# A change to a kernel

A Trainium2 kernel in raw Bass. Each change is traced through the code before it is run; then its result is given, and at the end why.

## The inputs

From the reference program:

~~~python
D_MODEL = 2048
BATCH = 1
SEQ = 256
DEPTH = 2
N_MIXERS = 3
EPS = 1e-6
Q_BLOCK = 128
MLSTM_HEADS = 8
MLSTM_DV = D_MODEL // MLSTM_HEADS
MLSTM_DQK = MLSTM_DV // 2
MLSTM_CHUNK = 128
MLSTM_CONV = 3
MLSTM_QK_CH = 2 * MLSTM_HEADS * MLSTM_DQK
MLSTM_COLS = MLSTM_QK_CH + 2 * MLSTM_HEADS * MLSTM_DV + 4 * MLSTM_HEADS
MLA_HEADS = D_MODEL // 128
MLA_NOPE = 128
MLA_ROPE = 64
MLA_DV = 128
MLA_KV_RANK = 512
ROPE_BASE = 10000.0
MLA_COLS = MLA_HEADS * (MLA_NOPE + MLA_ROPE) + MLA_KV_RANK + MLA_ROPE
DIL_GROUPS = ((128, 1), (512, 4), (2048, 16))
DIL_HEADS = D_MODEL // 256
DIL_DH = 128
DIL_COLS = len(DIL_GROUPS) * 3 * DIL_HEADS * DIL_DH
N_EXPERTS = 16
N_GROUPS = 4
EXPERTS_PER_GROUP = N_EXPERTS // N_GROUPS
TOP_K = 2
D_EXPERT = D_MODEL // 4
kernel_name = "hybrid_mlstm_mla_dilated_moe_encoder"
~~~

The reference program's inputs, by name, type and shape:

~~~text
x: float32 [1, 256, 2048]
norm_mix: float32 [2, 2048]
norm_ffn: float32 [2, 2048]
a_w_in: float32 [1, 2048, 6176]
a_conv_w: float32 [1, 3, 2048]
a_gate_b: float32 [1, 32]
a_out_norm: float32 [1, 2048]
a_w_out: float32 [1, 2048, 2048]
b_w_in: float32 [1, 2048, 3648]
b_kv_norm: float32 [1, 512]
b_w_ukv: float32 [1, 512, 4096]
b_q_norm: float32 [1, 192]
b_k_norm: float32 [1, 192]
b_w_out: float32 [1, 2048, 2048]
c_w_in: float32 [0, 2048, 9216]
c_q_norm: float32 [0, 3, 128]
c_k_norm: float32 [0, 3, 128]
c_w_out: float32 [0, 1024, 2048]
router_w: float32 [2048, 16]
router_b: float32 [16]
moe_w_gate: float32 [2, 16, 2048, 512]
moe_w_up: float32 [2, 16, 2048, 512]
moe_w_down: float32 [2, 16, 512, 2048]
~~~

## The kernel

This version passes the check below. Parts that the changes do not touch are left out, as marked.

~~~python
import concourse.bass as bass
from concourse import mybir
from contextlib import ExitStack
P = 128
D = 2048
SEQ = 256
NT = SEQ // P
DC = D // P
EPS = 1e-6
UNIT_K = 4
UNIT_C = 512
RING = 8
# ... lines 13 to 27 left out
N_EXP = 16
# ... lines 29 to 84 left out
    return expert(u) and (k in singles or k >= PAIRS * PAIR_UNITS - HALVES)
def places():
    slots, turns, held = [], [], [0] * EARLY
    def seat(k):
        return k if k < WIDE - ONCE else k + ONCE if k < WIDE else (k - ONCE) % WIDE
    for u in range(U_ALL):
        if u < U_MOE0:
            s = u % RING
        elif u < U_CKV:
            s = seat(u - U_MOE0)
        elif u < U_MOE1:
            s = (u - U_CKV) % RING
        else:
            k = seat(u - U_MOE1)
            s = (k + U_MOE1 - U_CKV) % RING if k < RING else k
        if not expert(u) or s % 2 == 0 or split(u):
            held[s] += 1
        slots.append(s)
        turns.append(held[s])
    return slots, turns
PLACE, TURN = places()
S_CKV = U_MOE0
S_PAIRS = S_CKV + 4
S_BOUT = S_PAIRS + 5 * (HEADS_B // 2)
S_ALL = S_BOUT + 16
ROW = 40
NORMS = ("n0", "n2")
TURNS = ("h", "n2")
N2_BANKS = (4, 6, 2, 0)
FINAL_BANKS = (2, 0, 2, 0)
OVER_PE = (("gathered", 4 * OVER_PAIRS + 4), ("a_turned", OVER_PAIRS), ("sel_turned", OVER_PAIRS), ("y_done", 3 * OVER_PAIRS),
           ("scattered", 8 * OVER_PAIRS))
OVER_ACT = (("sig", OVER_PAIRS), ("at_ready", OVER_PAIRS), ("y_ready", 4 * OVER_PAIRS))
OVER_DVE = (("sel_ready", OVER_PAIRS + 1), ("xg_ready", 4 * OVER_PAIRS + 4), ("a_ready", 2 * OVER_PAIRS),
            ("sct_ready", OVER_PAIRS), ("x_added", 8 * OVER_PAIRS), ("y_low", 4 * OVER_PAIRS))
def pair_turn(l, i):
    return LAYER_PAIRS * l + i + (OVER_PAIRS if i >= MIDDLE else 0)
def gather_turn(l, i):
    return LAYER_GATHERS * l + i + (OVER_PAIRS + 1 if i >= MIDDLE else 0)
OUT_BANKS = (((6, 7), (0, 1), (2, 3), (0, 1)), ((6, 7), (4, 5), (1, 3), (0, 2)))
HEAD_ORDER = ((0, 0), (0, 1), (0, 2), (1, 0), (1, 1), (1, 2), (0, 3), (1, 3),
              (2, 0), (2, 1), (2, 2), (2, 3), (3, 0), (3, 1), (3, 2), (3, 3))
OUT_ORDER = ((0, 0), (0, 1), (0, 2), (1, 0), (1, 1), (1, 2), (2, 0), (2, 1),
             (0, 3), (1, 3), (2, 2), (2, 3), (3, 0), (3, 1), (3, 2), (3, 3))
N_PAIR = HEADS_B // 2
FIRST_BANKS = (0, 1, 4, 5, 6, 7, 4, 5)
class Chain:
    def __init__(self, eng, sem, base=0):
        self.eng, self.sem, self.base, self.n = eng, sem, base, 0
    def __call__(self, ins):
        self.n += 1
        ins.then_inc(self.sem, 1)
        self.eng.wait_ge(self.sem, self.base + self.n)
def trunk(nc, w, out):
    f32 = mybir.dt.float32
    i32 = mybir.dt.int32
    ALU = mybir.AluOpType
    ACT = mybir.ActivationFunctionType
    AX = mybir.AxisListType
    ds = bass.ds
    ctx = ExitStack()
    with ctx:
        def sb(name, shape, dt=f32):
            return ctx.enter_context(nc.sbuf_tensor(name, shape, dt))
        sems = {}
        def sem(name):
            if name not in sems:
                sems[name] = ctx.enter_context(nc.semaphore(name))
            return sems[name]
        f32r = mybir.dt.float32r
        start = (nc.sbuf_base + 63) // 64 * 64
        top = [start]
        def at(name, offset, shape, dt=f32):
            return nc.alloc_sbuf_tensor_at(name, shape, dt, offset=offset)
        def sb(name, shape, dt=f32):
            n = 4
            for d in shape[1:]:
                n *= d
            offset, top[0] = top[0], top[0] + (n + 31) // 32 * 32
            assert top[0] <= nc.sbuf_usable_end, (name, top[0])
            return at(name, offset, shape, dt)
        X = sb("X", [P, NT, D])
        XN = sb("XN", [P, NT, D])
# ... lines 168 to 173 stand in the diff
        WIDE_DOUBLE = at("WIDED", over_at - 2 * UNIT_K * UNIT_C * 4, [P, 2, UNIT_K, UNIT_C])
        DOUBLE = {}
        ring, LO = [], []
        for s in range(RING):
            here = top[0]
            if s % 2 == 0:
                DOUBLE[s] = at(f"DOUBLE{s}", here, [P, 2, UNIT_K, UNIT_C])
            ring.append(sb(f"ring{s}", [P, UNIT_K, UNIT_C]))
            LO.append(at(f"LO{s}", here, [P, UNIT_K, UNIT_C], f32r))
        DOUBLE[RING + 2], DOUBLE[RING + 4], DOUBLE[RING + 6] = OVER_DOUBLE[1], WIDE_DOUBLE, OVER_DOUBLE[0]
        CON = sb("CON", [P, C_ALL])
        VEC = sb("VEC", [P, V_ALL])
        RW = sb("RW", [P, DC, N_EXP])
        VFF = sb("VFF", [P, 2, DC])
        RB = sb("RB", [P, N_EXP])
        SSQ = sb("SSQ", [P, 8])
        FLAG = sb("FLAG", [P, 2], i32)
        SM = sb("SM", [P, 2, 8])
        SMA = sb("SMA", [P, 2, NT * HEADS_A])
        MPB = sb("MPB", [P, NT])
        ONES_R = sb("ONES_R", [64, P], f32r)
        RSB = sb("RSB", [P, SEQ])
        GBC = sb("GBC", [P, 2])
        RST = sb("RST", [P, NT])
        SSB = sb("SSB", [P, NT, D // UNIT_C])
        TRI_R, ONE_R = (sb(f"{n}_R", [P, P], f32r) for n in ("TRI", "ONE"))
        PS = ctx.enter_context(nc.psum_tensor("PS", [P, 8, 512], f32))
        IDENT = CON[:, C_ID:C_ID + P]
        TRI = CON[:, C_TRI:C_TRI + P]
        ONES = CON[:, C_ONE:C_ONE + P]
        AREA_W = 13760
        area_at = top[0]
        AREA = sb("AREA", [P, AREA_W])
        WGP = [at(f"WG_{n}", area_at + 4 * a, [P, DC, P], f32r) for n, a in (("hi", 4096), ("lo", 6144))]
        WKRP = [at(f"WKR_{n}", area_at + 4 * a, [P, DC, ROPE], f32r) for n, a in (("hi", 10680), ("lo", 11704))]
        CKH = at("CKH", area_at + 4 * 11704, [P, RC, SEQ], f32r)
        CKL = at("CKL", area_at + 4 * 12728, [P, RC, SEQ], f32r)
        def carve(whole, limit, sizes):
            at_, views = 0, {}
            for name, shape in sizes:
                n = 1
                for s in shape:
                    n *= s
                v = whole[:, at_:at_ + n]
                if len(shape) == 2:
                    v = v.rearrange("p (a b) -> p a b", a=shape[0])
                if len(shape) == 3:
                    v = v.rearrange("p (a b c) -> p a b c", a=shape[0], b=shape[1])
                views[name] = v
                at_ += n
            assert at_ <= limit, at_
            return views
        XNF = XN[:, :, :].rearrange("p t d -> p (t d)")
        a_ = carve(AREA, AREA_W, [
            ("QKT", (DC, SEQ)), ("VA", (NT, HEADS_A, VW)), ("R", (SEQ,)), ("COLT", (8, ROW)), ("MP", (8,)),
            ("RSEL", (2, 2 * SEQ)), ("KW", (2, P)), ("CS", (2, VW)), ("Z", (2, SEQ)),
            ("NS", (4, VW)), ("DEN", (8,)), ("DT", (2, SEQ)), ("OGS", (NT, UNIT_C))])
        a_["WG"] = a_["RSEL"][:, 0, :].rearrange("p (c n) -> p c n", c=DC)
        a_["T"] = a_["OGS"]
        HTH = at("HTH", area_at, [P, DC, SEQ], f32r)
        HTL = at("HTL", area_at + 4 * DC * SEQ, [P, NT, HEADS_A // 2, 2 * VW], f32r)
        RS = [at(f"RS_{n}", area_at + 4 * (8808 + SEQ * 2 * n), [P, 2 * SEQ], f32r) for n in range(2)]
        XT0 = at("XT0", over_at, [P, DC, SEQ])
        a_.update(carve(XNF, 2 * D, [
            ("PAD", (2, SEQ + 2)), ("CT", (2, SEQ)), ("SGC", (2, SEQ)), ("LI", (SEQ,)),
            ("LF", (SEQ,)), ("T1", (SEQ,)), ("T2", (SEQ,)), ("B", (SEQ,)), ("RQ", (4, SEQ))]))
        b_ = carve(AREA, 11704, [
            ("OT", (DC, SEQ)), ("KVP", (2 * NT, UNIT_C)), ("QP", (NT, PAIR_Q)), ("QG", (DQ_B,)), ("KG", (DQ_B,)),
            ("KR", (NT, ROPE)), ("KRT", (NT, ROPE)), ("KRR", (NT, ROPE)), ("SS", (8,)), ("RT", (8,)), ("RN", (8,)),
            ("HB", (3072,))])
        b_.update(carve(AREA, DC * SEQ, [("CKV", (NT, RANK)), ("FREE", (DC, ROPE)), ("T", (2, 512)), ("JUNK", (RANK,))]))
        b_["WKR"] = AREA[:, 9656:10680].rearrange("p (c n) -> p c n", c=DC)
        b_["T4"] = AREA[:, 4608:6656].rearrange("p (a b) -> p a b", a=4)
        KRX = AREA[0:ROPE, 7424:7680]
        XNT = XNF.rearrange("p (n a b) -> p n a b", n=8, a=4)
        DIAG = a_["R"].rearrange("p (t c) -> p t c", t=NT)
        SQUARES = [AREA[:, UNIT_C * n:UNIT_C * (n + 1)] for n in range(1, 8)] + [a_["OGS"][:, 0, :]]
        FILL = a_["DT"].rearrange("p a b -> p (a b)")
        def gate_types(v, y):
            return v.rearrange("p c (y d h) -> p c y d h", y=2, d=2)[:, :, y, :, 0:HEADS_A]
        HB = [XNF[:, 0:3072], b_["HB"]]
        SQ = XNF[:, 3072:4096]
        m_ = carve(AREA, 9104, [
            ("XT", (DC, SEQ)), ("SEL", (2, P)), ("SELG", (2, P)), ("XG", (DC, P)), ("SIG", (F,)), ("A", (F,)),
# ... lines 258 to 261 left out
        DOUBLE[RING] = at(f"DOUBLE{RING}", area_at + 4 * 9664, [P, 2, UNIT_K, UNIT_C])
        DOUBLE[WIDE] = at(f"DOUBLE{WIDE}", area_at, [P, 2, UNIT_K, UNIT_C])
        YH, YL = (at(f"Y_{n}", area_at + 4 * a, [P, 4, UNIT_C], f32r) for n, a in (("hi", 0), ("lo", 2048)))
        SCT = at("SCT", area_at + 4 * 9392, [P, SEQ], f32r)
        MK = at("MK", area_at + 4 * 9104, [P, NT, N_EXP], f32r)
# ... lines 267 to 274 left out
        def hb(p, at, shape):
# ... lines 276 to 278 left out
            v = HB[p][:, at:at + n]
# ... lines 280 to 293 left out
        def vec(at, n=1):
            return VEC[:, ds(at, n)]
        def vec4(at):
            return VEC[:, at:at + 4].unsqueeze(2).broadcast_to([P, 4, P])
        def ps4(bank):
            return PS[:, bank, :].rearrange("p (a b) -> p a b", a=4)
        def unit_arrived(eng, u):
            eng.wait_ge(sem(f"unit_loaded_{PLACE[u]}"), 16 * TURN[u])
# ... lines 302 to 305 left out
        def in_double(u):
            return DOUBLE[PLACE[u] // 2 * 2][:, PLACE[u] % 2, :, :]
        def gate_rows(layer):
            return (w[n][layer].rearrange("e (q p k) f -> e q p (k f)", p=P, k=2 * UNIT_K)
# ... lines 310 to 312 left out
        def half(v, k):
            return v[:, UNIT_K * UNIT_C * k:UNIT_K * UNIT_C * (k + 1)]
# ... lines 315 to 328 left out
        def _(sp):
            used = sem("unit_used")
            def unit(u, src, i=0):
                if U_CKV <= u < U_CKV + RING:
                    sp.wait_ge(used, U_MOE0 + in_turn(u - U_MOE0 - WIDE + ONCE) + 1)
                elif u >= RING:
                    sp.wait_ge(used, u - RING + 1 + 8 * i)
                slot = ring[PLACE[u]]
                sp.dma_start(flat(slot) if len(src.shape) == 2 else slot[:, :, 0:src.shape[-1]], src)\
                    .then_inc(sem(f"unit_loaded_{PLACE[u]}"), 16)
# ... lines 339 to 356 left out
            def k_view(m):
                return m.rearrange("(q k p) c -> q p k c", p=P, k=UNIT_K)
            def experts(layer, base):
                wg, wu = gate_rows(layer)
                wd = down_rows(layer)
                def room(k, units):
                    last = max(in_turn(before_in_slot(k + n)) for n in range(units))
                    sp.wait_ge(used, base + last + 1)
                def double(u, src):
                    sp.dma_start(flat4(DOUBLE[PLACE[u]]), src).then_inc(sem(f"unit_loaded_{PLACE[u]}"), 16)
                def single(u, src):
                    sp.dma_start(in_double(u).rearrange("p k c -> p (k c)"), half(src, u % 2))\
                        .then_inc(sem(f"unit_loaded_{PLACE[u]}"), 16)
# ... lines 370 to 374 left out
                if layer == 0:
                    sp.wait_ge(used, U_AOUT)
# ... lines 377 to 382 left out
                for k in (0, 2, 4):
                    sp.wait_ge(used, base + k - RING + 2)
# ... lines 385 to 388 left out
                sp.wait_ge(used, base - 1)
                early_half(6)
                early_half(10)
                sp.wait_ge(used, base)
# ... lines 393 to 442 left out
            sp.wait_ge(used, U_CKV - WIDE + RING + ONCE + 2)
# ... lines 444 to 469 left out
        def _(pool):
            pool.dma_start(VFF[:, :, :].rearrange("p l (q k) -> p l q k", k=2 * UNIT_K),
                           w["norm_ffn"].rearrange("l (q p k) -> p l q k", p=P, k=2 * UNIT_K)).then_inc(sem("gains_loaded"), 16)
# ... lines 473 to 475 left out
            for g in range(4):
                pool.wait_ge(sem("x0_hi"), NT * g + 1)
                o = (slice(None), slice(4 * g, 4 * g + 4), slice(0, P))
                pool.tensor_tensor(XTL[o], XNT[:, NT * g, :, :], XTH[o], ALU.subtract).then_inc(sem("x0_low"), 1)
# ... lines 480 to 484 left out
            for l in range(2):
                if l:
                    for n in range(8):
# ... lines 488 to 490 left out
                        pool.tensor_tensor(XTL[o], b_["T4"][:, n % 4, :].rearrange("p (a b) -> p a b", a=4), XTH[o],
                                           ALU.subtract).then_inc(sem("xt_ready"), 1)
                    for g in range(4):
                        pool.wait_ge(sem("ot_hi"), g + 1)
                        pool.tensor_tensor(XTL[:, 4 * g:4 * g + 4, :], b_["OT"][:, 4 * g:4 * g + 4, :],
                                           XTH[:, 4 * g:4 * g + 4, :], ALU.subtract).then_inc(sem("ot_ready"), 1)
# ... lines 497 to 513 left out
        def _(pe):
            used = sem("unit_used")
# ... lines 516 to 524 left out
            def token_unit(s, banks, lhs, k0, first, last, by_block=False, tokens=None, weights_first=False):
                n = width(s)
                high, low = HI[s % 2], LO[PLACE[stream(s)]]
                passes = [(0, high, "hi"), (1, high, "tokens"), (0, low, "weights")]
# ... lines 529 to 532 left out
                    pe.wait_ge(sem(tokens[0]), tokens[2])
                for blocks in ([0], [1]) if by_block else ([0, 1],):
                    for p, (part, weights, what) in enumerate(passes):
                        if what == "tokens" and tokens:
                            pe.wait_ge(sem(tokens[1]), tokens[2])
                        if what == "weights":
                            pe.wait_ge(sem("lo_ready"), s + 1)
                        for kk in range(UNIT_K):
                            for t in blocks:
                                mm = pe.matmul(PS[:, banks[t], 0:n], lhs(k0 + kk, t)[part], weights[:, kk, 0:n],
                                               start=first and kk == 0 and p == 0, stop=last and kk == UNIT_K - 1 and p == 2)
                    if by_block and blocks == [0]:
                        mm.then_inc(sem("first_block"), 1)
                mm.then_inc(used, 1)
            def XTP(k, t):
                return XTH[:, k, t * P:(t + 1) * P], XTL[:, k, t * P:(t + 1) * P]
            def HTP(k, t):
                g, kk = divmod(k, 4)
                return HTH[:, 2 * g + kk // 2 + 8 * (kk % 2), t * P:(t + 1) * P], HTL[:, t, g, kk * P:(kk + 1) * P]
            def CKT(k, t):
                return CKH[:, k, t * P:(t + 1) * P], CKL[:, k, t * P:(t + 1) * P]
            def router_side(l, free, before):
                def turn(b):
                    for t in range(NT):
                        pe.wait_ge(sem(free), before + 2 * b + t + 1)
                        for k in range(4):
                            c = 4 * b + k
                            last = pe.transpose(PS[:, 4 + t, k * P:(k + 1) * P], X[:, t, c * P:(c + 1) * P], IDENT)
                        last.then_inc(sem("x_turned"), 1)
                def logits(b):
                    pe.wait_ge(sem("x_columns"), 8 * l + 2 * b + NT)
                    for g in range(4):
                        c = 4 * b + g
                        two = RW[:, c:c + 2, :] if g < 3 else RW[:, c - 1:c + 1, :]
                        mm = pe.matmul(PS[32 * g:32 * g + 32, 6, 0:SEQ], two.rearrange("p c e -> p (c e)"),
                                       XTF[l][:, c, :], start=(b == 0), stop=(b == 3))
                        if b == 3:
                            mm.then_inc(sem("logit_parts"), 1)
                def logit_sums():
                    pe.wait_ge(sem("parts_copied"), l + 1)
                    for t in range(NT):
                        last = pe.matmul(PS[:, 7, N_EXP * t:N_EXP * (t + 1)], PART[:, t * P:(t + 1) * P],
                                         CON[:, C_SUM:C_SUM + N_EXP], start=True, stop=True)
                    last.then_inc(sem("logits"), 1)
                return turn, logits, logit_sums
            def chunks(tag, n):
                return "xt_hi", "xt_ready", 8 * TURNS.index(tag) + NT * (n + 1)
            def fill(*columns):
                for n in columns:
                    pe.matmul(PS[:, 3, 0:n], FILL[:, 0:P], FILL[:, 0:n], start=True, stop=True)
            def turn_first(n):
                g, t = divmod(n, NT)
                if t == 0 and g < 3:
                    pe.wait_ge(sem(f"x_loaded_{g}"), 16)
                if n >= 6:
                    pe.wait_ge(sem("x0_tmp"), n - 3)
                for k in range(4):
                    c = 4 * g + k
                    last = pe.transpose(PS[:, FIRST_BANKS[n], k * P:(k + 1) * P], X[:, t, c * P:(c + 1) * P], IDENT)
                last.then_inc(sem("x0_turned"), 1)
            pe.wait_ge(sem("vec_ready"), 1)
            fill(512, 512)
            pe.wait_ge(sem("consts_loaded"), 32)
            pe.transpose(PS[:, 2, 0:32], ROWS3[:, :], IDENT[0:32, 0:32]).then_inc(sem("vectors_turned"), 1)
            for n in range(2):
                turn_first(n)
            fill(512)
            for n in range(2, 4):
                turn_first(n)
            def spread_roots():
                pe.wait_ge(sem("vec_ready"), 4)
                pe.wait_ge(sem("diag_ready"), 1)
                for t in range(NT):
                    last = pe.matmul(PS[:, 7, t * P:(t + 1) * P], FILL[:, 0:P], DIAG[:, t, :], start=True, stop=True)
                last.then_inc(sem("roots_spread"), 1)
            for b in range(4):
                for n in range(4):
                    u = U_QK + 4 * b + n
                    pe.wait_ge(sem("hi_ready"), u + 1)
                    if b == 0:
# ... lines 613 to 640 stand in the diff
            def v_block(b):
                if b < 2:
                    pe.wait_ge(sem("qk_free"), 10 + 2 * b)
                else:
                    pe.wait_ge(sem("v_free"), 2 * (b - 1))
                for n in range(4):
                    token_unit(U_V + 4 * b + n, (2 * (b % 2), 2 * (b % 2) + 1), XTP, UNIT_K * n, n == 0, n == 3)
            v_block(0)
            pe.wait_ge(sem("few_lo"), 1)
            pe.wait_ge(sem("qk_free"), 16)
            for k in range(DC):
                last = three(PS[:, 6, 0:SEQ], [v[:, k, :] for v in WGP], (XTH[:, k, :], XTL[:, k, :]), k == 0, k == DC - 1)
            last.then_inc(sem("gate_rows"), 1)
            v_block(1)
            v_block(2)
            pe.wait_ge(sem("scans_done"), 1)
            pe.wait_ge(sem("rows_ready_act"), 3)
            for n in range(8):
                c, q = divmod(n, 4)
                last = pe.transpose(PS[:, 7, n * ROW:(n + 1) * ROW], a_["RQ"][0:ROW, q, c * P:(c + 1) * P],
                                    IDENT[0:ROW, 0:ROW])
            last.then_inc(sem("cols_turned"), 1)
            v_block(3)
            VA, QKT = a_["VA"], a_["QKT"]
            for h in range(HEADS_A):
                def o_unit(n):
                    u = U_O + 2 * h + n
                    if n == 0 and h % 2 == 0:
                        pe.wait_ge(sem("o_free"), h + 2)
                    q = (2 * h + n) % 4
                    token_unit(u, (6, 7), XTP, UNIT_K * q, q == 0, q == 3)
                q_t = [QKT[:, h, c * P:(c + 1) * P] for c in range(2)]
                k_t = [QKT[:, 8 + h, c * P:(c + 1) * P] for c in range(2)]
                pe.wait_ge(sem("r_staged"), h + 1)
                if h % 2 and h > 1:
                    pe.wait_ge(sem("xt_tmp"), h - 1)
                for n in range(2):
                    last = pe.matmul(PS[:, 1, :], ONES_R[0:ROW, :], RS[n][0:ROW, :], start=(n == 0), stop=(n == 1))
                last.then_inc(sem("r_spread"), 1)
                if h:
                    pe.wait_ge(sem("intra_ready"), 4 * h)
                else:
                    pe.wait_ge(sem("v_free"), 2 * (D // UNIT_C))
                for c in range(2):
                    last = pe.transpose(PS[:, 2, c * P:(c + 1) * P], k_t[c], IDENT)
                last.then_inc(sem("k_turned"), 1)
                for c in range(2):
                    last = pe.matmul(PS[:, 0, c * P:(c + 1) * P], k_t[c], q_t[c], start=True, stop=True)
                last.then_inc(sem("scores_a"), 1)
                o_unit(0)
                if h:
                    pe.wait_ge(sem("inter_read"), h)
                pe.wait_ge(sem("kw_ready"), h + 1)
                for d in range(2):
                    last = pe.matmul(PS[:, 3 + d, 0:DV_A + 1], a_["KW"][:, d, :], VA[:, d, h, 0:DV_A + 1],
                                     start=True, stop=True)
                last.then_inc(sem("state_done"), 1)
                o_unit(1)
                pe.wait_ge(sem("state_ready"), h + 1)
                for d in range(2):
                    last = pe.matmul(PS[:, 3 + d, 0:DV_A + 1], q_t[1 - d], a_["CS"][:, d, 0:DV_A + 1],
                                     start=True, stop=True)
                last.then_inc(sem("inter_done"), 1)
                pe.wait_ge(sem("dt_ready"), h + 1)
                if h % 2 == 0 and h:
                    for t in range(NT):
                        pe.wait_ge(sem("xn_ready"), h - 1 + t)
                        turn_tokens(XN, h // 2 - 1, t, 1 - t)
                for j in range(4):
                    d, c = divmod(j, 2)
                    if j >= 2:
                        pe.wait_ge(sem("intra_ready"), 4 * h + j - 1)
                    pe.matmul(PS[:, (5, 2)[j % 2], 0:DV_A + 1], a_["DT"][:, d, c * P:(c + 1) * P],
                              VA[:, c, h, 0:DV_A + 1], start=True, stop=True).then_inc(sem("intra_done"), 1)
            def head_unit(k):
                b, n = HEAD_ORDER[k]
                token_unit(U_AOUT + k, OUT_BANKS[0][b], HTP, UNIT_K * n, n == 0, n == 3, k == 15, chunks("h", n))
            turn, logits, logit_sums = router_side(0, "aout_free", 0)
            pe.wait_ge(sem("router_loaded"), 32)
            pe.wait_ge(sem("o_free"), 2 + HEADS_A)
# ... lines 721 to 765 left out
            def experts(l, base):
# ... lines 767 to 793 left out
                def pair(m, j, g, following, arrived, slot, consumed, whole, prev, first=False):
# ... lines 795 to 798 left out
                    for q in range(2):
                        if first:
                            gather(m, g, (2 * q, 2 * q + 1), True)
                        for up in range(2):
                            for k in range(2):
# ... lines 804 to 808 left out
                                for kk in range(UNIT_K):
                                    c = 8 * q + UNIT_K * k + kk
                                    for e in range(2):
                                        last = pe.matmul(PS[64 * e:64 * e + 64, up, :], m_["XG"][:, c, 64 * e:64 * e + 64],
                                                         slot(units[e])[:, kk, :], start=(c == 0), stop=(c == DC - 1))
                                        if kk == UNIT_K - 1:
# ... lines 815 to 868 left out
                for i in range(PAIRS):
# ... lines 870 to 884 left out
                    pair(m, pair_turn(l, i), gather_turn(l, i), ahead, arrived, lambda n: in_double(u0 + n), used, True,
# ... lines 886 to 892 left out
            for n in range(4):
                token_unit(S_CKV + n, (4, 5), XTP, UNIT_K * n, n == 0, n == 3, False, chunks("n2", n), True)
# ... lines 895 to 897 left out
            for k in range(DC):
                last = three(PS[0:ROPE, 0, 0:SEQ], [v[:, k, :] for v in WKRP], (XTH[:, k, :], XTL[:, k, :]),
                             k == 0, k == DC - 1)
            last.then_inc(sem("krope_done"), 1)
            def q_unit(i, n):
                if n == 0 and i:
                    pe.wait_ge(sem("q_read"), 2 * i)
                token_unit(S_PAIRS + 5 * i + n, (6, 7), XTP, UNIT_K * n, n == 0, n == 3)
# ... lines 906 to 909 left out
            def out_unit(k):
                b, n = OUT_ORDER[k]
                token_unit(S_BOUT + k, OUT_BANKS[1][b], XTP, UNIT_K * n, n == 0, n == 3, k == 15, ("ot_hi", "ot_ready", n + 1))
# ... lines 913 to 1016 left out
        def _(act):
# ... lines 1018 to 1024 left out
            def high(s):
# ... lines 1026 to 1029 left out
                act.activation(HI[s % 2][:, :, 0:n], ring[PLACE[u]][:, :, 0:n], ACT.Copy).then_inc(sem("hi_ready"), 1)
            def first_high(n):
                g, t = divmod(n, NT)
                act.wait_ge(sem("x0_tmp"), n + 1)
                act.activation(XTH[:, 4 * g:4 * g + 4, t * P:(t + 1) * P], XNT[:, n, :, :], ACT.Copy).then_inc(sem("x0_hi"), 1)
# ... lines 1035 to 1063 left out
            for u in range(3, U_V + 4):
                if u > 3:
                    high(u)
                if u == 3:
                    act.wait_ge(sem("roots_spread"), 1)
                    act.activation(RSB[:, :], PS[:, 7, 0:SEQ], ACT.Copy).then_inc(sem("roots_copied"), 1)
# ... lines 1070 to 1175 left out
            def final_high(g):
                for t in range(NT):
                    n = 2 * g + t
                    act.wait_ge(sem("xt_tmp"), 8 + n + 1)
                    act.activation(XTH[:, 4 * g:4 * g + 4, t * P:(t + 1) * P],
                                   b_["T4"][:, n % 4, :].rearrange("p (a b) -> p a b", a=4), ACT.Copy).then_inc(sem("xt_hi"), 1)
            def experts(l, base):
# ... lines 1183 to 1187 left out
                for g in range(4):
                    q, k = g // 2, UNIT_K * (g % 2)
                    for t in range(NT):
                        act.activation(XN[:, t, UNIT_C * g:UNIT_C * (g + 1)].rearrange("p (k j) -> p k j", k=UNIT_K),
                                       X[:, t, :].rearrange("p (q j k) -> p q k j", q=2, k=2 * UNIT_K)[:, q, k:k + UNIT_K, :],
# ... lines 1193 to 1296 left out
            def out_high(g):
                act.wait_ge(sem("o_copied"), 4 * g + 4)
                act.activation(XTH[:, 4 * g:4 * g + 4, :], b_["OT"][:, 4 * g:4 * g + 4, :], ACT.Copy).then_inc(sem("ot_hi"), 1)
# ... lines 1300 to 1327 left out
            o_copy(6)
            high(S_BOUT + 4)
            heads_copy(7)
            high(S_BOUT + 5)
            exps(7)
            high(S_BOUT + 6)
            high(S_BOUT + 7)
            probs_copy(7)
            high(S_BOUT + 8)
            o_copy(7)
            out_high(3)
            for n in range(9, 13):
                high(S_BOUT + n)
            for b in range(4):
                if b < 3:
                    high(S_BOUT + 13 + b)
                squares(1, "bout_free", 0, b)
            rooted(2)
            sigmoid_table(2)
            experts(1, U_MOE1)
        @block.vector
        def _(dve):
            tt, ts, stt, red = dve.tensor_tensor, dve.tensor_scalar, dve.scalar_tensor_tensor, dve.tensor_reduce
            dve.memset(FILL, 1.0).then_inc(sem("vec_ready"), 1)
            dve.wait_ge(sem("vectors_turned"), 1)
            dve.tensor_copy(VEC[:, V_MIX:V_ALL], PS[:, 2, 0:32]).then_inc(sem("vec_ready"), 1)
            dve.wait_ge(sem("vec_ready"), 2)
            link = Chain(dve, sem("vector_chain"))
            def low(s):
                u, n = stream(s), width(s)
                dve.wait_ge(sem("hi_ready"), s + 1)
                tt(LO[PLACE[u]][:, :, 0:n], ring[PLACE[u]][:, :, 0:n], HI[s % 2][:, :, 0:n], ALU.subtract)\
                    .then_inc(sem("lo_ready"), 1)
            def final_turned(g):
                for t in range(NT):
                    n = 2 * g + t
                    dve.wait_ge(sem("turned"), 8 + n + 1)
                    if n >= 4:
                        dve.wait_ge(sem("xt_ready"), 8 + n - 3)
                    tt(b_["T4"][:, n % 4, :].rearrange("p (a b) -> p a b", a=4), ps4(N2_BANKS[g] + t),
                       vec4(V_MIX + 16 + 4 * g), ALU.mult).then_inc(sem("xt_tmp"), 1)
            def first_turned(n):
                g, t = divmod(n, NT)
                dve.wait_ge(sem("x0_turned"), n + 1)
                tt(XNT[:, n, :, :], ps4(FIRST_BANKS[n]), vec4(V_MIX + 4 * g), ALU.mult).then_inc(sem("x0_tmp"), 1)
            def first_low(g):
                dve.wait_ge(sem("x0_hi"), NT * g + NT)
                o = (slice(None), slice(4 * g, 4 * g + 4), slice(P, 2 * P))
                tt(XTL[o], XNT[:, NT * g + 1, :, :], XTH[o], ALU.subtract).then_inc(sem("x1_low"), 1)
            first_turned(0)
            first_turned(1)
            first_low(0)
            first_turned(2)
            first_turned(3)
            low(0)
            low(1)
            first_low(1)
            first_turned(4)
            first_turned(5)
            low(2)
            first_low(2)
            first_turned(6)
            first_turned(7)
            dve.wait_ge(sem("vectors_turned"), 2)
            dve.tensor_copy(VEC[:, 0:V_ROWS], PS[:, 7, 0:V_ROWS]).then_inc(sem("vec_ready"), 1)
            dve.tensor_copy(VEC[:, V_OUT:V_MIX], PS[:, 7, 128:144]).then_inc(sem("vec_ready"), 1)
            dve.wait_ge(sem("squares"), 8)
            link(red(SSQ[:, 0:2], SSB[:, :, :], AX.X, ALU.add))
            ts(SSQ[:, 2:4], SSQ[:, 0:2], 1.0 / D, EPS, ALU.mult, ALU.add).then_inc(sem("means"), 1)
            first_low(3)
            dve.wait_ge(sem("vec_ready"), 4)
            dve.wait_ge(sem("roots"), 1)
            link(dve.reciprocal(SSQ[:, 6:8], SSQ[:, 4:6]))
            ts(DIAG[:, 0, :], IDENT, SSQ[:, 6:7], None, ALU.mult)
            ts(DIAG[:, 1, :], IDENT, SSQ[:, 7:8], None, ALU.mult).then_inc(sem("diag_ready"), 1)
            dve.wait_ge(sem("x0_low"), 4)
            dve.wait_ge(sem("x1_low"), 4)
            link(dve.memset(a_["PAD"], 0.0))
            PAD, CT, SGC = a_["PAD"], a_["CT"], a_["SGC"]
            def conv(c):
# ... lines 1408 to 1414 stand in the diff
                link(ts(CT[:, p, :], PAD[:, p, 1:SEQ + 1], vec(V_CONV + 16 + c), None, ALU.mult))
                link(stt(CT[:, p, :], PAD[:, p, 0:SEQ], vec(V_CONV + c), CT[:, p, :], ALU.mult, ALU.add))
                stt(CT[:, p, :], PAD[:, p, 2:SEQ + 2], vec(V_CONV + 32 + c), CT[:, p, :], ALU.mult, ALU.add)\
                    .then_inc(sem("conv_done"), 1)
            def silu(c):
                dve.wait_ge(sem("conv_sig"), c + 1)
                stt(a_["QKT"][:, c, :], CT[:, c % 2, :], DQK_A ** -0.5 if c < HEADS_A else 1.0, SGC[:, c % 2, :],
                    ALU.mult, ALU.mult).then_inc(sem("qk_ready"), 1)
            for u in range(3, U_V + 4):
                low(u)
                if u == 4:
                    dve.wait_ge(sem("few_hi"), 2)
                    for y in range(2):
                        last = tt(gate_types(WGP[1], y), a_["WG"].rearrange("p c (d y h) -> p c d y h", d=2, y=2)[:, :, :, y, :],
                                  gate_types(WGP[0], y), ALU.subtract)
                    last.then_inc(sem("few_lo"), 1)
                if u >= 4:
                    conv(u - 4)
                if u >= 5:
                    silu(u - 5)
            low(U_V + 4)
            silu(15)
            low(U_V + 5)
            LI, LF, T1, T2, B, R, RQ, MP = (a_[n] for n in ("LI", "LF", "T1", "T2", "B", "R", "RQ", "MP"))
            dve.wait_ge(sem("gate_rows"), 1)
            dve.memset(a_["VA"][:, :, :, DV_A:VW], 1.0)
            dve.wait_ge(sem("gate_bias"), 64)
            dve.memset(RQ[0:ROW, :, :], 0.0)
            tt(LI[0:ROW, :], PS[0:ROW, 6, 0:SEQ], RSB[0:ROW, :], ALU.mult)
            link(tt(LF[0:ROW, :], PS[64:64 + ROW, 6, 0:SEQ], RSB[64:64 + ROW, :], ALU.mult))
            ts(LI[0:ROW, :], LI[0:ROW, :], GBC[0:ROW, 0:1], None, ALU.add)
            link(ts(LF[0:ROW, :], LF[0:ROW, :], GBC[0:ROW, 1:2], None, ALU.add))
            stt(T1[0:ROW, :], LF[0:ROW, :], -1.0, LF[0:ROW, :], ALU.mult, ALU.max).then_inc(sem("abs_ready"), 1)
            link(ts(LF[0:ROW, :], LF[0:ROW, :], 0.0, None, ALU.min))
            dve.wait_ge(sem("gate_functions"), 2)
            link(tt(LF[0:ROW, :], LF[0:ROW, :], T1[0:ROW, :], ALU.subtract))
            def span(v, d, c):
                rows = slice(0, 32) if d == 0 else slice(32, ROW)
                s = v[rows, c * P:(c + 1) * P]
                return s if d == 0 else s[:, ::-1]
            def one(v, d, at):
                rows = slice(0, 32) if d == 0 else slice(32, ROW)
                return v[rows, at:at + 1]
            for d in range(2):
                for c in range(2):
                    last = dve.tensor_tensor_scan(span(B, d, c), span(CON[:, C_ONE:C_ONE + SEQ], d, 0), span(LF, d, c), 0.0,
                                                  ALU.mult, ALU.add)
            link(last)
            link(tt(RQ[0:ROW, 0, :], LI[0:ROW, :], B[0:ROW, :], ALU.subtract))
            for d in range(2):
                c1 = d
                last = dve.tensor_tensor_scan(span(R, d, c1), span(CON[:, C_ONE:C_ONE + SEQ], d, 0),
                                              span(RQ[:, 0, :], d, c1), 0.0, ALU.mult, ALU.max)
            link(last)
            for d, at in ((0, P - 1), (1, P)):
                tt(one(MP, d, 0), one(B, d, at), one(R, d, at), ALU.add)
                last = ts(one(MP, d, 1), one(R, d, at), -1.0, None, ALU.mult)
            link(last)
            for d in range(2):
                c2 = 1 - d
                last = dve.tensor_tensor_scan(span(R, d, c2), span(CON[:, C_ONE:C_ONE + SEQ], d, 0),
                                              span(RQ[:, 0, :], d, c2), one(MP, d, 0), ALU.mult, ALU.max)
            link(last)
            link(tt(T2[0:ROW, :], B[0:ROW, :], R[0:ROW, :], ALU.add))
            dve.drain().then_inc(sem("scans_done"), 1)
            for u in range(U_V + 6, U_O):
                low(u)
            dve.wait_ge(sem("cols_turned"), 1)
            COLT, RSEL, Z, NS, DEN = (a_[n] for n in ("COLT", "RSEL", "Z", "NS", "DEN"))
            link(dve.tensor_copy(COLT, PS[:, 7, 0:8 * ROW].rearrange("p (a b) -> p a b", b=ROW)))
            def stage(h):
                for d in range(2):
                    last = ts(RS[0][0:ROW, d * SEQ:(d + 1) * SEQ], R[0:ROW, :],
                              CON[0:ROW, C_ID + 32 * d + h:C_ID + 32 * d + h + 1], None, ALU.mult)
                link(last)
                for d in range(2):
                    last = stt(RS[1][0:ROW, d * SEQ:(d + 1) * SEQ], R[0:ROW, :],
                               CON[0:ROW, C_ID + 32 * d + h:C_ID + 32 * d + h + 1], RS[0][0:ROW, d * SEQ:(d + 1) * SEQ],
                               ALU.mult, ALU.subtract)
                last.then_inc(sem("r_staged"), 1)
# ... lines 1495 to 1908 left out
def constants():
# ... lines 1910 to 1919 left out
    at = p % 32 - np.where(p >= 96, N_EXP, 0)
    c[:, C_SUM:C_SUM + N_EXP] = at == np.arange(N_EXP)[None, :]
# ... lines 1922 to 1940 left out
~~~

## The check

Each version is built for the chip and then run in the instruction-level simulator with its race detector on. The run must end, and the outputs must be finite and agree with the reference within bounds. A version can fail by a data race, a semaphore race, a deadlock, NaN or inf, wrong values, a read of memory that it has not written, or a refusal by the build. The simulator fills memory that was never written with NaN and refuses most reads of bytes that still belong to an earlier tile.

## Change 1, to the kernel above

~~~diff
--- before.py
+++ after.py
@@ -168,6 +168,7 @@
         XTH = sb("XTH", [P, DC, SEQ], f32r)
         over_at = top[0]
         XTL = sb("XTL", [P, DC, SEQ], f32r)
+        XT_BOTH = at("XT_BOTH", over_at - DC * SEQ * 4, [P, 2, DC, SEQ], f32r)
         HI = [sb(f"HI{s}", [P, UNIT_K, UNIT_C], f32r) for s in range(2)]
         OV = [at(f"OV{s}", over_at + s * UNIT_K * UNIT_C * 4, [P, UNIT_K, UNIT_C]) for s in range(4)]
         OVER_DOUBLE = [at(f"OVD{s}", over_at + 2 * s * UNIT_K * UNIT_C * 4, [P, 2, UNIT_K, UNIT_C]) for s in range(2)]
@@ -613,28 +614,42 @@
                         pe.wait_ge(sem("x0_hi"), NT * n + NT)
                     if b == 1 and n == 0:
                         pe.wait_ge(sem("roots_copied"), 1)
+                    if b:
+                        for ch in range(4):
+                            if b >= 2 and n == 0:
+                                pe.wait_ge(sem("qk_free"), 4 * (b - 2) + ch + 1)
+                            for kk in range(UNIT_K):
+                                k = UNIT_K * n + kk
+                                pe.matmul(PS[:, 4 * (b % 2) + ch, :], HI[u % 2][:, kk, ch * P:(ch + 1) * P],
+                                          XT_BOTH[:, :, k, :], start=k == 0, stop=k == DC - 1)
+                        pe.wait_ge(sem("lo_ready"), u + 1)
+                        for ch in range(4):
+                            for kk in range(UNIT_K):
+                                k = UNIT_K * n + kk
+                                last = pe.matmul(PS[:, 4 * (b % 2) + ch, SEQ:2 * SEQ], LO[PLACE[u]][:, kk, ch * P:(ch + 1) * P],
+                                                 XTH[:, k, :], start=False, stop=k == DC - 1)
+                        last.then_inc(used, 1)
+                        continue
                     for p, (weights, tokens) in enumerate(((HI[u % 2], XTH), (HI[u % 2], XTL), (LO[PLACE[u]], XTH))):
-                        if b == 0 and p == 1:
+                        if p == 1:
                             pe.wait_ge(sem("x0_low"), n + 1)
                             pe.wait_ge(sem("x1_low"), n + 1)
                         if p == 2:
                             pe.wait_ge(sem("lo_ready"), u + 1)
-                        if b == 0 and n == 3 and p == 1:
+                        if n == 3 and p == 1:
                             spread_roots()
                         for ch in range(4):
-                            if b >= 2 and n == 0 and p == 0:
-                                pe.wait_ge(sem("qk_free"), 4 * (b - 2) + ch + 1)
                             for kk in range(UNIT_K):
                                 k = UNIT_K * n + kk
-                                last = pe.matmul(PS[:, 4 * (b % 2) + ch, 0:SEQ], weights[:, kk, ch * P:(ch + 1) * P],
+                                last = pe.matmul(PS[:, ch, 0:SEQ], weights[:, kk, ch * P:(ch + 1) * P],
                                                  tokens[:, k, :], start=k == 0 and p == 0, stop=k == DC - 1 and p == 2)
                     last.then_inc(used, 1)
-                    if b == 0 and n < 2:
+                    if n < 2:
                         if n == 1:
                             pe.wait_ge(sem("vectors_loaded"), 16 * 5)
                         for t in range(NT):
                             turn_first(2 * n + 4 + t)
-                    if b == 0 and n == 1:
+                    if n == 1:
                         pe.wait_ge(sem("x0_tmp"), 6)
                         pe.transpose(PS[:, 7, 0:V_ROWS], ROWS[0:V_ROWS, :], IDENT[0:V_ROWS, 0:V_ROWS])
                         pe.transpose(PS[:, 7, 128:144], ROWS2[:, :], IDENT[0:16, 0:16]).then_inc(sem("vectors_turned"), 1)
@@ -1408,7 +1423,12 @@
                 p = c % 2
                 dve.wait_ge(sem("unit_used"), U_QK + 4 * (c // 4) + 4)
                 dve.wait_ge(sem("roots_copied"), 1)
-                tt(PAD[:, p, 1:SEQ + 1], PS[:, c % 8, 0:SEQ], RSB[:, :], ALU.mult).then_inc(sem("qk_free"), 1)
+                product = PS[:, c % 8, 0:SEQ]
+                if c >= 4:
+                    link(dve.tensor_copy(PAD[:, p, 1:SEQ + 1], PS[:, c % 8, SEQ:2 * SEQ]))
+                    link(tt(PAD[:, p, 1:SEQ + 1], product, PAD[:, p, 1:SEQ + 1], ALU.add))
+                    product = PAD[:, p, 1:SEQ + 1]
+                tt(PAD[:, p, 1:SEQ + 1], product, RSB[:, :], ALU.mult).then_inc(sem("qk_free"), 1)
                 dve.wait_ge(sem("qk_free"), c + 1)
                 if c >= 2:
                     dve.wait_ge(sem("qk_ready"), c - 1)
~~~

### Trace

1. The hunks.
- Hunk 1 adds `XT_BOTH`, f32r, shape [128, 2, 16, 256], placed by address at `over_at - DC * SEQ * 4`.
- Hunk 2 (TensorE, QK projection) gives b = 1..3 a new path. One `HI` pass reads `XT_BOTH[:, :, k, :]` and writes the whole bank `4 * (b % 2) + ch`. One `LO` pass writes columns 256..511. It uses `qk_free`, `lo_ready` and `unit_used`. Block b = 0 keeps three passes into `PS[:, ch, 0:SEQ]`.
- Hunk 3 (VectorE `conv`) adds, for c ≥ 4, a copy of the upper bank half into `PAD`, an add of the lower half, then the multiply in place. It adds two `link` increments.

2. Where `XT_BOTH` lies. `DC * SEQ * 4` = 16·256·4 = 16384 bytes, a multiple of 32, so `sb` adds no padding. `XTH` covers [over_at − 16384, over_at) and `XTL` covers [over_at, over_at + 16384). Index 0 of the alias falls on `XTH` and index 1 on `XTL`, with the same (k, token) order. `at` does not move `top`, so no space grows.

3. Who writes those bytes, and under which name? The writers ahead of the b = 1 read are `first_high` (`XTH[:, 4g:4g+4, ...]`), the pool `tensor_tensor(XTL[o], ...)` and `first_low`. Nothing writes under the name `XT_BOTH`. Does the refusal of bytes that "belong to an earlier tile" reach such a read?
- The printed code holds an alias case: `low(s)` writes `LO{s}` over `ring{s}`, and `LO` is then read under its own name. That is a rewrite under a new name, not a read across names.
- `in_double` reads `DOUBLE`, which `double` and `single` load under that name.
- `OV`, `HTH` and `XT0` are likewise aliases whose writers are partly in lines left out.
- No printed line shows a read across names, and the Trainium skill does not say how the simulator treats one between tensors placed by address.

The bytes are fully written: g = 0..3 times t = 0, 1 cover all 16 chunks and both token halves, and both writers have dtype f32r like the alias. All three tensors are placed by raw address and live for the whole kernel, so `XTH` and `XTL` are not released tiles. On the printed lines the read returns written data; the name remains the one exposed point.

4. Order of those reads. At b = 0 TensorE waits `x0_hi` ≥ 2n + 2, up to 8 at n = 3. At p = 1 it waits `x0_low` and `x1_low` ≥ n + 1, up to 4. These waits sit in the TensorE stream ahead of every b ≥ 1 matmul, so all eight high and eight low writes have completed before the first `XT_BOTH` read at b = 1, n = 0.

5. Operand legality. The moving operand is [128, 2, 256] with steps 4096 and 1 elements. The row of `XT_BOTH` is 8192 elements, so the later step stays inside the partition's row and is under the 16-bit limit. It has 512 columns. The output `PS[:, bank, :]` is 512 fp32, exactly one bank, which the Trainium skill, "PSUM — Partial Sum Buffer", gives as the limit of one matmul. Both operands are f32r. The output is 2-D and the moving operand 3-D, with equal counts of 512.

6. Accumulation, b = 1, bank 4 (ch = 0).
- n = 0, k = 0 has `start=True`. It clears the bits of the bank and writes all 512 columns on 128 partitions, which sets every bit.
- k = 1..3 add. The `LO` pass with `start=False` adds onto columns 256..511, whose bits are set.
- n = 1, 2 add likewise.
- At n = 3, k = 15 the `HI` matmul carries `stop=True`, and four `LO` matmuls follow into the same bank, the last again with stop.

Does the early stop break the sum? The same skill page states that `last_mm` behaves as no flag and that bits stay set until the next `first_mm`. The `LO` matmuls therefore still add. The lower half ends as HI·XTH and the upper as HI·XTL + LO·XTH, which are the three old products. Each ch has its own bank, so no start clears another group's bits.

7. Do the newly written upper halves collide with other users?
- b = 1 writes banks 4..7 whole. `FIRST_BANKS` puts `turn_first` n = 2..7 in banks 4, 5, 6, 7, 4, 5, read by `first_turned`, which raises `x0_tmp`. `first_high(n)` waits `x0_tmp` ≥ n + 1, so TensorE's wait `x0_hi` ≥ 8 implies all eight reads finished.
- Bank 7 also holds the vector transposes, copied with `vec_ready` 3 and 4; `spread_roots` waits `vec_ready` ≥ 4. It also holds the roots, and `roots_copied` ≥ 1 is still waited at b = 1, n = 0, above the new branch.
- b = 2 writes banks 0..3 after `qk_free` ≥ ch + 1 = 1..4, from conv(0..3).
- b = 3 writes banks 4..7 after `qk_free` ≥ 5..8, from conv(4..7).

8. Does `qk_free` cover the new PSUM reads? In conv(4) the copy reads `PS[:, 4, 256:512]` and is linked. The add reads `PS[:, 4, 0:256]` and is linked. The multiply then issues and raises `qk_free` to 5. Both PSUM reads have completed through the `link` waits before that. Later users hold too: `v_block(0)` waits 10 for banks 0, 1 (c = 8, 9), `v_block(1)` waits 12 for banks 2, 3, and the gate rows wait 16 for bank 6.

9. Reads against matmul completion. conv(c) waits `unit_used` ≥ U_QK + 4(c//4) + 4. Each unit still raises `used` once, on its last `LO` matmul. The Trainium skill, "TensorE: Matmul & The Clock Gate", states that matmuls end in program order, so that one increment covers the `HI` matmuls as well. The counts seen by SP and by `high` are unchanged.

10. `PAD` on VectorE. The copy in conv(4) writes `PAD[:, 0, 1:257]`, last read by conv(2)'s linked `ts`, linked `stt` and final `stt` (`conv_done`). Is that last read finished? conv(3) waits `qk_ready` ≥ 2, and conv(2)'s result is used by silu(2) only after `conv_sig` ≥ 3. The loop order is: u = 6 conv(2), u = 7 conv(3) then silu(2), u = 8 conv(4). silu(2)'s wait `conv_sig` ≥ 3 precedes conv(4). The ScalarE lines raising `conv_sig` are left out. Between the two accesses also stand conv(3)'s self-waits, on instructions issued after that `stt` on a FIFO queue. The copy takes the exact position and range of the old first write.
- The add reads one PSUM and one SBUF input, within the limit of one PSUM tensor input.
- The in-place multiply reads `PAD` after the `link` wait, and its two SBUF inputs both start at partition 0.
- The columns 0 and 257 stay zero.

11. Semaphore counts and cycles. `Chain` counts its own calls, so 24 more increments shift nothing among the printed waits. For b = 2, n = 0, TensorE needs `qk_free` 1..4, then `lo_ready` ≥ U_QK + 9. With `unit_used` counted from U_QK = 0, as the loop `conv(u - 4)` implies, VectorE issues conv(0..3) at u = 4..7 and low(8) at u = 8. For b = 3, conv(4..7) run at u = 8..11 and wait `used` ≥ 8, which b = 1 supplies. No wait points forward at its own producer. The removed `b == 0` conditions drop no wait, because `continue` confines that code to b = 0.

12. Weighing. The ordering, bank use, flags and arithmetic each close on a printed line. Two points stay open to the simulator: the read under the name `XT_BOTH`, and `LO` matmuls that follow a stop. The riskiest new access is the `XT_BOTH` read at b = 1, n = 0. Its bytes are written and ordered by `pe.wait_ge(sem("x0_hi"), NT * n + NT)` and the `x0_low` and `x1_low` waits. A refusal by name would be met there first, on every schedule, but no printed line establishes it. The version is expected to pass, with modest confidence.

Verdict before the run: it passes the check (chance of passing: 57 in 100).

### Result

The version read memory that it had not written, or went out of bounds.

~~~text
RuntimeError: Attempt to read data for sbuf tensor XT_BOTH_53 (id: 10) accessed memory that's potentially conflicting with
  - XTH_51 (line 158, 
~~~

## Trying a fix

The message refuses a read of `XT_BOTH_53` (id 10), because its bytes may conflict with `XTH_51`; 158 is the line given with `XTH_51`, and the text is cut after it. Change 1 places `XT_BOTH` by address over `XTH` and `XTL`, then TensorE reads `XT_BOTH[:, :, k, :]` at b = 1. Only `XTH` and `XTL` were written there, by `first_high`, the pool subtraction and `first_low`. The order is sound, but the bytes belong to other tensors, the point that step 3 left open. The repair must give writes and reads one tensor. Allocating `XT_BOTH` with `sb` and making `XTH` and `XTL` its indexed views does that at every use, while `over_at` must stay 16384 bytes below the new top. No other printed read added by the change crosses names.

~~~diff
--- before.py
+++ after.py
@@ -166,8 +166,7 @@
         X = sb("X", [P, NT, D])
         XN = sb("XN", [P, NT, D])
-        XTH = sb("XTH", [P, DC, SEQ], f32r)
-        over_at = top[0]
-        XTL = sb("XTL", [P, DC, SEQ], f32r)
-        XT_BOTH = at("XT_BOTH", over_at - DC * SEQ * 4, [P, 2, DC, SEQ], f32r)
+        XT_BOTH = sb("XT_BOTH", [P, 2, DC, SEQ], f32r)
+        over_at = top[0] - DC * SEQ * 4
+        XTH, XTL = XT_BOTH[:, 0, :, :], XT_BOTH[:, 1, :, :]
         HI = [sb(f"HI{s}", [P, UNIT_K, UNIT_C], f32r) for s in range(2)]
         OV = [at(f"OV{s}", over_at + s * UNIT_K * UNIT_C * 4, [P, UNIT_K, UNIT_C]) for s in range(4)]
~~~

Every write to `XTH` or `XTL` now goes through `XT_BOTH`, so the paired read meets its own bytes. Addresses, `over_at` and the 32768 bytes in total are unchanged. Other views placed over parts of `AREA` already work, which suggests ownership by byte. The risks are a left-out line that needs `XTH` as a tensor rather than a view, and the still untested `LO` matmuls after the early `stop`. Neither looks likely to fail. Chance of passing: 82 in 100.

The patched version stopped with an error in the simulator.

~~~text
RuntimeError: I-1787: start=False matmul into PS outside an open accumulation group in that PSUM bank (none started, already stopped, or the data belongs to another group): missing start=True?
~~~

### A second try, on top of the first

The first try cured its fault: the refusal by name is gone, and a second one that it hid now shows. The message names instruction I-1787, a `start=False` matmul into `PS` with no open group in its bank. Both passes in the new branch use `stop=k == DC - 1`. At n = 3 the four `HI` matmuls of each ch end at k = 15 and close that bank's group; the `LO` pass then begins with k = 12, `start=False`, in bank 4 for b = 1. Step 6 relied on the chip ignoring the stop; the check does not. One group needs one stop, on its last matmul. Running `LO` before `HI` at n = 3 lets one full-bank matmul start the group and another end it.

~~~diff
--- before.py
+++ after.py
@@ -615,17 +615,19 @@
                         pe.wait_ge(sem("roots_copied"), 1)
                     if b:
-                        for ch in range(4):
-                            if b >= 2 and n == 0:
-                                pe.wait_ge(sem("qk_free"), 4 * (b - 2) + ch + 1)
-                            for kk in range(UNIT_K):
-                                k = UNIT_K * n + kk
-                                pe.matmul(PS[:, 4 * (b % 2) + ch, :], HI[u % 2][:, kk, ch * P:(ch + 1) * P],
-                                          XT_BOTH[:, :, k, :], start=k == 0, stop=k == DC - 1)
-                        pe.wait_ge(sem("lo_ready"), u + 1)
-                        for ch in range(4):
-                            for kk in range(UNIT_K):
-                                k = UNIT_K * n + kk
-                                last = pe.matmul(PS[:, 4 * (b % 2) + ch, SEQ:2 * SEQ], LO[PLACE[u]][:, kk, ch * P:(ch + 1) * P],
-                                                 XTH[:, k, :], start=False, stop=k == DC - 1)
+                        for lower in ((False, True) if n < 3 else (True, False)):
+                            if lower:
+                                pe.wait_ge(sem("lo_ready"), u + 1)
+                            for ch in range(4):
+                                if b >= 2 and n == 0 and not lower:
+                                    pe.wait_ge(sem("qk_free"), 4 * (b - 2) + ch + 1)
+                                for kk in range(UNIT_K):
+                                    k = UNIT_K * n + kk
+                                    if lower:
+                                        last = pe.matmul(PS[:, 4 * (b % 2) + ch, SEQ:2 * SEQ],
+                                                         LO[PLACE[u]][:, kk, ch * P:(ch + 1) * P],
+                                                         XTH[:, k, :], start=False, stop=False)
+                                    else:
+                                        last = pe.matmul(PS[:, 4 * (b % 2) + ch, :], HI[u % 2][:, kk, ch * P:(ch + 1) * P],
+                                                         XT_BOTH[:, :, k, :], start=k == 0, stop=k == DC - 1)
                         last.then_inc(used, 1)
                         continue
~~~

Each bank now has one start at n = 0, k = 0 and one stop at n = 3, k = 15, both over all 512 columns, with every `LO` matmul between them. At n = 3 the `lo_ready` wait comes earlier; `low` needs `hi_ready`, not this unit's `HI` matmuls, so no cycle appears. `unit_used` still rises once, on the unit's last matmul. The sums change only in order. What weighs against it is a later fault not yet reached, in `conv` for instance. Chance of passing: 86 in 100.

The patched version passed the check.

The run confirms that one tensor name and a group closed by its last matmul satisfy the check. On the printed addresses, waits and flag rules, both edits satisfy the simulator's bookkeeping rather than mend wrong data. At n = 3 of b = 1..3 the `HI` matmuls now also wait for `lo_ready`.

## Why change 1 failed

Two rules of the simulator decide the case. Bytes of SBUF belong to the tensor under whose name they were written, and most reads through another tensor placed over them by address are refused, this one among them, as the first message shows. Before the change, TensorE read `XTH` and `XTL` under the names that their writers used.

The second message gives the other rule, for matmuls issued as these are, on all 128 partitions: a `start=False` matmul needs an open accumulation group in its PSUM bank, and a stop closes that group. Before the change, `stop=k == DC - 1 and p == 2` put the only stop in the last pass.

By the code, only the checker objects. The alias addresses exactly the written bytes, and the waits `x0_hi` ≥ 8, `x0_low` ≥ 4 and `x1_low` ≥ 4 precede the read. The early stop has no effect on the chip by the rule that step 6 takes from the Trainium skill. No version is shown run on a chip.

The trace in hindsight. Step 3 stood on the first fault: "Nothing writes under the name `XT_BOTH`." It then leaned on "All three tensors are placed by raw address and live for the whole kernel, so `XTH` and `XTL` are not released tiles." That sentence counts only if the refusal concerns released tiles alone, which was not checked, although the step did keep the name as "the one exposed point". The check's wording is bytes that "still belong to an earlier tile", with no condition of release. The step's own examples pointed the same way: `low(s)` writes `LO` before TensorE reads `LO`, and `double` loads `DOUBLE` before `in_double` is read.

Step 6 met the second fault and answered it with the chip's rule alone: "The `LO` matmuls therefore still add." The check also follows open groups, and the first try's run, once past the name, was refused there.

Step 12 listed both points as "open to the simulator", yet ranked a pass above them. For the name it set the `x0_hi`, `x0_low` and `x1_low` waits against the doubt, and those settle order but not ownership. The order and bank use of steps 4 and 7 to 11 hold, and the patched version, which passed, keeps the change's SBUF addresses, banks and `conv`.

To carry over. When a change lays a new tensor over existing SBUF tensors by address and reads through it, check that the bytes it reads were last written under the new tensor's name. Where they were written under an older name, the simulator refuses most such reads whatever the semaphores order, whereas slices of one tensor share its name. When a change splits an accumulation into passes of matmuls issued as these are, also check that no `start=False` matmul follows a stop in its bank and quadrants without a new start between them: the simulator refuses it even where the chip's flag would have no effect.
